# A change to a kernel

A Trainium2 kernel in raw Bass. Each change is traced through the code before it is run; then its result is given, and at the end why.

## The inputs

From the reference program:

~~~python
D_MODEL = 1024
BATCH = 1
SEQ = 1024
DEPTH = 1
DEC_BATCH = 8
DEC_SEQ = 8
PAST_LEN = 4096
PAGE_SIZE = 128
ATT_HEADS = 8
N_KV_HEADS = 2
HEAD_DIM = 64
ATT_WIDTH = ATT_HEADS * HEAD_DIM
ROPE_THETA = 500000.0
IDX_HEADS = 8
IDX_DIM = 64
TOPK_MAX = 256
Q_BLOCK = 128
GDN_HEADS = 4
GDN_DK = 128
GDN_DV = 128
GDN_WIDTH = GDN_HEADS * GDN_DV
GDN_CONV_DIM = 2 * GDN_HEADS * GDN_DK + GDN_WIDTH
CONV_K = 4
GDN_CHUNK = 64
MIX_WIDTH = ATT_WIDTH + GDN_WIDTH
D_FF = 2816
LN_EPS = 1e-5
NORM_EPS = 1e-6
DEEP_ALPHA = (2 * DEPTH) ** 0.25
DEEP_BETA = (8 * DEPTH) ** -0.25
SPLITS = (ATT_WIDTH, N_KV_HEADS * HEAD_DIM, N_KV_HEADS * HEAD_DIM, IDX_HEADS * IDX_DIM, IDX_DIM, IDX_HEADS,
          GDN_CONV_DIM, GDN_WIDTH, GDN_HEADS, GDN_HEADS)
IN_WIDTH = sum(SPLITS)
SPLIT_POINTS = tuple(int(s) for s in np.cumsum(SPLITS)[:-1])
kernel_name = 'dsa_gdn_macaron_deepnorm_step'
~~~

The reference program's inputs, by name, type and shape:

~~~text
x_prompt: float32 [1, 1024, 1024]
x_sample: float32 [8, 8, 1024]
cache_k: float32 [1, 320, 128, 2, 64]
cache_v: float32 [1, 320, 128, 2, 64]
cache_kidx: float32 [1, 320, 128, 64]
state_gdn: float32 [1, 8, 4, 128, 128]
state_conv: float32 [1, 8, 3, 1536]
page_table: int32 [8, 32]
ffn1_w_gate: float32 [1, 1024, 2816]
ffn1_w_up: float32 [1, 1024, 2816]
ffn1_w_down: float32 [1, 2816, 1024]
ln1_g: float32 [1, 1024]
ln1_b: float32 [1, 1024]
w_in: float32 [1, 1024, 3408]
conv_w: float32 [1, 4, 1536]
a_log: float32 [1, 4]
dt_bias: float32 [1, 4]
gdn_norm_w: float32 [1, 128]
w_o: float32 [1, 1024, 1024]
ln2_g: float32 [1, 1024]
ln2_b: float32 [1, 1024]
ffn2_w_gate: float32 [1, 1024, 2816]
ffn2_w_up: float32 [1, 1024, 2816]
ffn2_w_down: float32 [1, 2816, 1024]
ln3_g: float32 [1, 1024]
ln3_b: float32 [1, 1024]
~~~

## The kernel

This version passes the check below. Parts that the changes do not touch are left out, as marked.

~~~python
from contextlib import ExitStack
import numpy as np
import concourse.bass as bass
from concourse import mybir
F32 = mybir.dt.float32
F32R = mybir.dt.float32r
BF16 = mybir.dt.bfloat16
I32 = mybir.dt.int32
ALU = mybir.AluOpType
ACT = mybir.ActivationFunctionType
AX = mybir.AxisListType
P = 128
D = 1024
KT = D // P
PROMPT = 1024
DEC_B, DEC_T = 8, 8
SAMPLE = DEC_B * DEC_T
NT = PROMPT + SAMPLE
SLICES = 3
SL = 364
USED = (SL, SL, NT - 2 * SL)
TP = SLICES * SL
TILES = 9
# ... lines 24 to 27 left out
LN_EPS = 1e-5
NORM_EPS = 1e-6
def tile_width(t):
    return P if t < PROMPT // P else SAMPLE
def slices(t):
    return [slice(s * SL, (s + 1) * SL) for s in range(t)]
class Scope:
    def __init__(self, nc, ctx, name, side="left"):
        self.nc, self.ctx, self.name, self.side = nc, ctx, name, side
    def sb(self, name, shape, dt=F32):
        return self.ctx.enter_context(self.nc.sbuf_tensor(f"{self.name}_{name}", shape, dt, side=self.side))
    def ps(self, name, shape, dt=F32):
        return self.ctx.enter_context(self.nc.psum_tensor(f"{self.name}_{name}", shape, dt))
    def sem(self, name):
        return self.nc.alloc_semaphore(f"{self.name}_{name}")
class Named(dict):
    def __init__(self, sc):
        super().__init__()
        self.sc = sc
    def __missing__(self, name):
        self[name] = self.sc.sem(name)
        return self[name]
def three_pass(pe, out, w_hi, w_lo, x_hi, x_lo, ks, start=True, stop=True):
    last = None
    for n, k in enumerate(ks):
        for p, (w, x) in enumerate(((w_hi, x_hi), (w_hi, x_lo), (w_lo, x_hi))):
            for s in range(SLICES):
                last = pe.matmul(out[:, s, 0:USED[s]], w(k), x(k)[:, s * SL:s * SL + USED[s]],
                                 start=start and n == 0 and p == 0, stop=stop and n == len(ks) - 1 and p == 2)
    return last
def load_tokens(nc, x_prompt, x_sample, ident, res, x_hi, x_lo, raws, w_gate, w_up):
    with ExitStack() as ctx:
        sc = Scope(nc, ctx, "load")
        rows = sc.sb("rows", [P, 2, D])
        turned = sc.ps("turned", [P, 2, KT, P])
        rows_in = [sc.sem("rows_in0"), sc.sem("rows_in1")]
        turned_done, hi_done, lo_done, res_done, pads = (sc.sem(n) for n in (
            "turned_done", "hi_done", "lo_done", "res_done", "pads"))
        block = ctx.enter_context(nc.Block())
        @block.sync
        def _(sp):
            for t in range(TILES):
                w = tile_width(t)
                src = x_prompt[0, t * P:(t + 1) * P, :] if t < TILES - 1 else x_sample.rearrange("b t d -> (b t) d")
                if t >= 2:
                    sp.wait_ge(turned_done, t - 1)
                sp.dma_start(rows[0:w, t % 2, :], src).then_inc(rows_in[t % 2], 16)
        @block.gpsimd
        def _(pool):
            load_first(pool, raws, w_gate, w_up, sc.sem("first_in"))
# ... lines 78 to 90 left out
        def _(act):
            for t in range(TILES):
                w, c = tile_width(t), t * P
                act.wait_ge(turned_done, t + 1)
                act.activation(x_hi[:, :, c:c + w], turned[:, t % 2, :, 0:w], ACT.Copy).then_inc(hi_done, 1)
        @block.vector
        def _(dve):
            for buf in (x_hi, x_lo, res):
                dve.memset(buf[:, :, NT:TP].bitcast(F32) if buf is not res else buf[:, :, NT:TP], 0.0)
            for t in range(TILES):
                w, c = tile_width(t), t * P
                dve.wait_ge(hi_done, t + 1)
                dve.tensor_scalar(res[:, :, c:c + w], turned[:, t % 2, :, 0:w], ALPHA, None,
                                  ALU.mult).then_inc(res_done, 1)
                dve.tensor_tensor(x_lo[:, :, c:c + w], turned[:, t % 2, :, 0:w],
                                  x_hi[:, :, c:c + w].bitcast(F32), ALU.subtract).then_inc(lo_done, 1)
def first_weights(sc, name):
    return {k: sc.sb(f"{name}_raw_{k}", [P, 1024]) for k in "gu"}
def load_first(eng, raws, w_gate, w_up, sem):
    for kind, w in (("g", w_gate), ("u", w_up)):
# ... lines 111 to 116 stand in the diff
    return sum((u in POOL_SHIFTS) == own for u in range(t))
def halves_before(t, half, own):
    g = t // 3 * 3
# ... lines 120 to 126 stand in the diff
        row_mean = sc.sb("row_mean", [P, 2])
        eps, table = sc.sb("eps", [P, 1]), sc.sb("table", [P, 1])
        var = sc.sb("var", [P, TILES])
        raw = dict(raws, d=sc.sb("raw_d", [P, 1024]))
        res_scaled, pads_set = sc.sem("res_scaled"), sc.sem("pads_set")
        hi = {k: sc.sb(f"hi_{k}", [P, 1024], F32R) for k in "gu"}
        lo = {k: sc.sb(f"lo_{k}", [P, 1024], F32R) for k in "gu"}
        d_hi = sc.sb("hi_d", [P, 2, 1024], F32R)
        d_lo = sc.sb("lo_d", [P, 2, 1024], F32R)
        act_buf = sc.sb("hidden", [P, 2, TP])
        h_hi = sc.sb("h_hi", [P, 2, 2, TP], F32R)
        h_lo = sc.sb("h_lo", [P, 2, 2, TP], F32R)
        ps_a = sc.ps("ps_a", [P, SLICES, 512])
        ps_b = sc.ps("ps_b", [P, SLICES, 512])
# ... lines 141 to 146 stand in the diff
            own_rows = sc.sb("y_rows", [P, 2, D])
            y_rows = [own_rows[:, 0, :], own_rows[:, 1, :], raw["d"][:, :], raw["g"][:, :], raw["u"][:, :],
                      act_buf[:, 0, 0:D], act_buf[:, 1, 0:D], total[:, 0:D]]
            y_rows.append(y_rows[1])
        raw_in = {k: sc.sem(f"raw_in_{k}") for k in "gud"}
        whi_done = {k: sc.sem(f"whi_done_{k}") for k in "gud"}
        wlo_done = {k: sc.sem(f"wlo_done_{k}") for k in "gud"}
        gate_filled, up_filled, down_filled = (sc.sem(n) for n in ("gate_filled", "up_filled", "down_filled"))
        silu_done, mul_done, hhi_done, hlo_done, added_a, added_b = (sc.sem(n) for n in (
            "silu_done", "mul_done", "hhi_done", "hlo_done", "added_a", "added_b"))
        filled = {"g": gate_filled, "u": up_filled}
        block = ctx.enter_context(nc.Block())
        def weight_block(w, n):
            return w[0, :, bass.ts(n, P)].rearrange("(k p) f -> p k f", p=P)
        def load(eng, kind, n, first):
            if not first:
                eng.wait_ge(wlo_done[kind], n)
            if kind == "d":
                src = w_down[0, bass.ts(n, P), :]
                dst = raw["d"][:, :]
            else:
                src = weight_block(w_gate if kind == "g" else w_up, n)
                dst = raw[kind][:, :].rearrange("p (k f) -> p k f", k=KT)
            eng.dma_start(dst, src).then_inc(raw_in[kind], 16)
        @block.sync
        def _(sp):
# ... lines 173 to 175 left out
            for k, kind in enumerate("gu"):
                sp.wait_ge(wlo_done[kind], FB)
                sp.dma_start(raw[kind][:, :], w_down[0, bass.ts(FB - 2 + k, P), :]).then_inc(raw_in[kind], 16)
            if store is not None:
                column_load(sp, g_col[:, :], g_vec, s["shift_in"])
                sp.dma_start(b_row[:, :], b_vec.partition_broadcast(P)[:, 0, :]).then_inc(s["shift_in"], 16)
                for t in STORE_ORDER:
# ... lines 183 to 187 left out
                    dst = y_prompt[0, t * P:(t + 1) * P, :] if t < TILES - 1 else y_sample.rearrange("b t d -> (b t) d")
                    sp.dma_start(dst, y_rows[t][0:w, :]).then_inc(s["first_out" if t == 1 else "rows_out"], 16)
                sp.wait_ge(s["first_out"], 16)
                sp.wait_ge(s["rows_out"], 16 * (TILES - 1))
        @block.gpsimd
        def _(pool):
# ... lines 194 to 199 stand in the diff
                    pool.wait_ge(s["rows_act"], 2 * n + 2)
                    pool.tensor_tensor(y_rows[t], y_rows[t], b_row[:, :], ALU.add).then_inc(s["shifted"], 1)
        @block.tensor
        def _(pe):
            def gates(g, par, first=False):
                for fb in range(2):
# ... lines 206 to 211 left out
                    three_pass(pe, ps_a, lambda k: hi["g"][:, k * P:(k + 1) * P],
                               lambda k: lo["g"][:, k * P:(k + 1) * P],
                               lambda k: x_hi[:, k], lambda k: x_lo[:, k], range(KT)).then_inc(gate_filled, 1)
# ... lines 215 to 224 left out
            def residual_means(parts):
                for i in parts:
                    if i == 0:
                        pe.wait_ge(s["residual_summed"], KT - 1)
                    if i == 2:
                        pe.wait_ge(s["centred"], 1)
                    pe.matmul(stat[:, i % 2, 0:SL], ones_mean[:, :], total[:, cols[i]], start=True, stop=True
                              ).then_inc(s["mean_done"], 1)
            def turn(group, half):
# ... lines 234 to 425 left out
        def _(dve):
# ... lines 427 to 444 left out
            def centre(i):
                dve.wait_ge(s["mean_done"], i + 1)
                dve.tensor_tensor(res[:, :, cols[i]], res[:, :, cols[i]],
                                  stat[:, i % 2, 0:SL].unsqueeze(1).to_broadcast([P, KT, SL]),
                                  ALU.subtract).then_inc(s["centred"], 1)
            def sum_squares(m):
                dve.wait_ge(s["squared"], m + 1)
                if m >= 2:
                    dve.wait_ge(s["squares_summed"], m - 1)
                dve.tensor_tensor(total[:, :], total[:, :], act_buf[:, m % 2, :], ALU.add
                                  ).then_inc(s["squares_summed"], 1)
            def invert():
                dve.wait_ge(s["var_done"], 1)
                dve.tensor_copy(var[:, :], stat[:, 1, 0:TILES]).then_inc(s["var_copied"], 1)
# ... lines 459 to 537 left out
            for ps in (ps_a, ps_b):
                dve.memset(ps[:, SLICES - 1, USED[-1]:SL], 0.0).then_inc(pads_set, 1)
            weight_lo("g", 0)
            weight_lo("u", 0)
            dve.memset(eps[:, :], LN_EPS).then_inc(s["eps_set"], 1)
            for k in range(1, KT):
                if weigh:
                    dve.wait_ge(res_scaled, k + 1)
                if k >= 2:
                    dve.wait_ge(s["residual_summed"], k - 1)
                dve.tensor_tensor(total[:, :], res[:, 0, :] if k == 1 else total[:, :], res[:, k, :], ALU.add
                                  ).then_inc(s["residual_summed"], 1)
            per_chunk(dve, gates, down, lambda: down_lo(0))
# ... lines 551 to 727 stand in the diff
        s = Named(sc)
        block = ctx.enter_context(nc.Block())
        @block.sync
# ... lines 731 to 741 stand in the diff
                act.wait_ge(s["scaled"], k + 1)
                act.activation(x_hi[:, k, :], res[:, k, :], ACT.Identity, bias=gb[:, 1, k:k + 1]
                               ).then_inc(s["hi_done"], 1)
                act.activation(res[:, k, :], res[:, k, :], ACT.Identity, bias=gb[:, 1, k:k + 1]
                               ).then_inc(s["made"], 1)
        @block.vector
        def _(dve):
            def scale(k):
                dve.scalar_tensor_tensor(res[:, k, :], res[:, k, :], gb[:, 0, k:k + 1], rstd[:, :],
                                         ALU.mult, ALU.mult).then_inc(s["scaled"], 1)
            def low(k):
                dve.wait_ge(s["hi_done"], k + 1)
                dve.wait_ge(s["made"], k + 1)
                dve.tensor_tensor(x_lo[:, k, :], res[:, k, :], x_hi[:, k, :].bitcast(F32), ALU.subtract)
            dve.wait_ge(s["gb_in"], 32)
            scale(0)
            for k in range(1, KT):
                scale(k)
                low(k - 1)
            low(KT - 1)
HD = 64
# ... lines 763 to 765 left out
QKV_BLOCKS = 12
W_Q, W_K, W_V, W_QI, W_KI, W_WI, W_QKV, W_Z, W_BA = 0, 512, 640, 768, 1280, 1344, 1352, 2888, 3400
ROT = HD // 4
# ... lines 769 to 777 left out
def rope_tables():
    half = ROT // 2
# ... lines 780 to 788 left out
def index_work():
# ... lines 790 to 792 left out
    for c, pair in enumerate(pairs):
        for h in range(0, 8, 2):
            for part, head in ((0, h), (1, h + 1), (0, h + 1), (1, h)):
                t, lo, hi = pair[part]
                work.append((2 * c + part, t, head, lo, hi))
    return work
INDEX_FROM, INDEX_TO = 7, 12
# ... lines 800 to 808 left out
        first = (n - INDEX_FROM) * 16 + 2 * k
# ... lines 810 to 823 left out
    before = {}
# ... lines 825 to 829 left out
        sc = Scope(nc, ctx, "proj")
        raw = sc.sb("raw", [P, 2, 1024])
        w_hi = sc.sb("w_hi", [P, 2, 1024], F32R)
        w_lo = sc.sb("w_lo", [P, 2, 1024], F32R)
# ... lines 834 to 845 left out
        sq = sc.sb("sq", [P, 2, NT])
# ... lines 847 to 850 left out
        ps = [sc.ps("ps_a", [P, SLICES, 512]), sc.ps("ps_b", [P, SLICES, 512])]
# ... lines 852 to 857 left out
        rows = shared[0:27, TILES * P + TP:TILES * P + TP + QKV_BLOCKS * P]
# ... lines 859 to 862 left out
        block = ctx.enter_context(nc.Block())
        arrived, total, vec_blocks = [], [0, 0], [0]
        for n, (kind, _, parts) in enumerate(plan):
# ... lines 866 to 1056 left out
            def square(j):
                act.wait_ge(s["silu_done"], j + 1)
                if j >= 2:
                    act.wait_ge(s["spare_made"], before[("sum", j - 2)] + 1)
                act.activation(sq[:, j % 2, :], stage[:, j % 2, 0:NT], ACT.Square).then_inc(s["squared"], 1)
# ... lines 1062 to 1291 left out
        sc = Scope(nc, ctx, "delta")
# ... lines 1293 to 1305 left out
        block = ctx.enter_context(nc.Block())
        @block.sync
        def _(sp):
            for c in range(n_chunks):
                if c >= 2:
                    sp.wait_ge(s["turned"], c - 1)
                sp.dma_start(cur[:, c % 2], qkv_in[:, :, c * P:(c + 1) * P]).then_inc(s[f"staged{c % 2}"], 16)
            sp.wait_ge(s["state_done"], n_chunks)
            sp.dma_start(state_out, state[:, :, :]).then_inc(s["state_stored"], 16)
            sp.wait_ge(s["state_stored"], 16)
# ... lines 1316 to 1694 left out
    cols = slice(PROMPT, NT)
    upper, strict, causal_t, levels = masks
    with ExitStack() as ctx:
        sc = Scope(nc, ctx, "sdelta")
# ... lines 1699 to 1720 left out
        block = ctx.enter_context(nc.Block())
        state_rows = state[:, :, :, :].rearrange("p b h v -> p (b h) v")
        @block.sync
        def _(sp):
            sp.dma_start(cur[:, :, :], qkv_in[:, :, cols]).then_inc(s["staged"], 16)
            sp.dma_start(state_rows, state_in.rearrange("b h k v -> k (b h) v")).then_inc(s["state_loaded"], 16)
            sp.wait_ge(s["o_done"], 1)
            sp.dma_start(o_out, o[:, :, :].rearrange("p h v -> p (h v)")).then_inc(s["stored"], 16)
            for h in range(GH):
                sp.wait_ge(s["state_added"], h + 1)
                sp.dma_start(state_out[:, h].rearrange("b k v -> k b v"), state[:, :, h, :]).then_inc(s["stored"], 16)
            sp.wait_ge(s["stored"], 16 * (GH + 1))
        @block.gpsimd
        def _(pool):
            for dst, src in later_tables:
                pool.dma_start(dst, src).then_inc(s["later_in"], 16)
# ... lines 1737 to 1855 left out
                dve.tensor_tensor(dst[:, :, :], src[0:n], over_cols(scale, P), ALU.mult).then_inc(s["scaled"], 1)
# ... lines 1857 to 1931 left out
    _, numbers = nc.values_load_multi_w_load_instructions(pages[0:1, slot:slot + 4], engines=(engine,))
# ... lines 1933 to 1943 left out
        sc = Scope(nc, ctx, "ixs")
        raw = sc.sb("raw", [P, bufs, 4, P])
# ... lines 1946 to 1955 left out
        turned = sc.ps("turned", [P, 2, 512])
        dots = sc.ps("dots", [P, 2, 512])
        total = sc.ps("total", [P, 2, 512])
# ... lines 1959 to 1962 left out
        block = ctx.enter_context(nc.Block())
# ... lines 1964 to 1972 left out
        def _(sp):
            for n in range(total_steps):
                load_step(sp, mybir.EngineType.SP, "sp", n)
        @block.gpsimd
        def _(pool):
            for n in range(total_steps):
                load_step(pool, mybir.EngineType.Pool, "pool", n)
# ... lines 1980 to 2106 left out
    cols = []
    for _, w, total, eng in items:
        a = eng == "act"
        cols.append([w - TOPK + 1, 2 * TOPK - 1 - w, 2 if a else 1, -total if a else 0])
    table = np.broadcast_to(np.array(cols, np.float32).T[None], (P, 4, len(cols)))
# ... lines 2112 to 2121 left out
        self.table, self.bits = sc.sb(f"{name}_table", [P, 4, n]), sc.sb(f"{name}_bits", [P, TOP_BITS + n], I32)
        self.found, self.cand, self.hit, self.low, self.high = (
            sc.sb(f"{name}_{i}", [P, n], I32) for i in ("found", "cand", "hit", "low", "high"))
# ... lines 2125 to 2127 left out
        t, w, _, _ = self.items[i]
# ... lines 2129 to 2176 left out
        found, low, high, hit = (x[:, :] for x in (self.found, self.low, self.high, self.hit))
# ... lines 2178 to 2217 left out
        self.parts = sc.sb(f"{name}_parts", [P, 2 * ACT_PARTS])
# ... lines 2219 to 2252 left out
    for k, (n, a, _) in enumerate(slots):
# ... lines 2254 to 2259 left out
        sc = Scope(nc, ctx, "att")
        probs = sc.sb("probs", [P, 2, 2, PROMPT])
        probs_t = sc.sb("probs_t", [P, 2, 2, 8, P])
        peak, low = sc.sb("peak", [P, 4]), sc.sb("low", [P, 4])
# ... lines 2264 to 2272 left out
        turned = sc.ps("turned", [P, 2, 4, P])
# ... lines 2274 to 2276 left out
        block = ctx.enter_context(nc.Block())
# ... lines 2278 to 2280 left out
        def _(sp):
            for i, t in enumerate(order + [TILES - 1]):
                cols = slice(t * P, t * P + tile_width(t))
                sp.dma_start(q[:, :, cols], q_in[:, :, cols].rearrange("j p c -> p j c")).then_inc(s[f"q_in{i}"], 16)
            sp.wait_ge(s[f"q_in{TILES - 1}"], 16)
# ... lines 2286 to 2512 left out
def attend_sample(nc, ident, cache_k, cache_v, q_in, k_t, v_tok, sel_bf, pages, bias_s, mix_hi, mix_lo):
    pairs, chunks, bufs, lag = DEC_B // 2, PAGES // 4, 4, 10
    total = pairs * chunks
    owner = {0: ("sp", "sp", "act", "sp"), 1: ("act", "pool", "pool", "pool")}
    with ExitStack() as ctx:
        sc = Scope(nc, ctx, "ats")
# ... lines 2519 to 2529 left out
        low = sc.sb("low", [P, 2])
        sums = sc.sb("sums", [P, 2, chunks + 1])
        norm = sc.sb("norm", [P, 2])
        out = sc.sb("out", [P, 2, HD])
        turned = sc.ps("turned", [P, 2, 512])
# ... lines 2535 to 2540 left out
        block = ctx.enter_context(nc.Block())
# ... lines 2542 to 2577 left out
        def _(sp):
            for j in range(4):
                sp.dma_start(q[:, j, :], q_in[j, :, PROMPT:NT]).then_inc(s["q_in"], 16)
            load_all(sp, mybir.EngineType.SP, "sp")
        @block.gpsimd
        def _(pool):
            load_all(pool, mybir.EngineType.Pool, "pool")
# ... lines 2585 to 2729 left out
        def _(dve):
# ... lines 2731 to 2774 left out
            def scale(p):
# ... lines 2776 to 2784 left out
                for b2 in range(2):
                    for kv in range(2):
                        rows = slice(b2 * HD + kv * 32, b2 * HD + kv * 32 + 32)
                        ins = dve.tensor_scalar(out[rows, :, :],
# ... lines 2789 to 2791 left out
            def lo(p):
                dve.wait_ge(s["hi_done"], p + 1)
                for e in range(2):
                    ins = dve.tensor_tensor(mix_view(mix_lo, half(e), p), out_view(half(e), e),
                                            mix_view(mix_hi, half(e), p).bitcast(F32), ALU.subtract)
                ins.then_inc(s["lo_done"], 1)
            for it in range(total + lag + 4):
# ... lines 2799 to 2801 left out
                if p >= 1 and c == 0:
                    scale(p - 1)
                if 0 <= it - lag < total:
                    copy_probs(it - lag)
                if 0 <= it - 1 < total:
                    read_tops(it - 1)
# ... lines 2808 to 2820 stand in the diff
        def _(sp):
# ... lines 2822 to 2833 stand in the diff
            for par in range(2):
                pool.wait_ge(s[f"raw_in{par}"], 48)
            for m in range(KT):
# ... lines 2837 to 2855 stand in the diff
                act.wait_ge(s["res_in"], 16 * KT)
# ... lines 2857 to 2869 stand in the diff
                dve.memset(bank[:, SLICES - 1, USED[-1]:SL], 0.0).then_inc(s["pads_set"], 1)
# ... lines 2871 to 2889 stand in the diff
    t = {"ident": np.eye(P, dtype=np.float32), "ones": np.ones((P, P), np.float32),
         "ones_mean": np.full((P, P), 1.0 / D, np.float32)}
    t["cos"], t["sin"] = rope_tables()
# ... lines 2893 to 2908 left out
        sc = Scope(nc, ctx, name)
        s = Named(sc)
        block = ctx.enter_context(nc.Block())
        @block.sync
        def _(sp):
            for dst, src in pairs:
                sp.dma_start(dst, src).then_inc(s["in"], 16)
            sp.wait_ge(s["in"], 16 * len(pairs))
        @block.vector
        def _(dve):
            for buf in zeros:
                dve.memset(buf[:, :, :], 0.0)
            dve.wait_ge(s["in"], 16 * len(pairs))
            for dst, src in casts:
                dve.tensor_copy(dst, src)
def decoder_step(nc, a, t, out):
    def dram(name, shape):
        return nc.dram_tensor(name, shape, F32).ap()
    q_d, z_d = (dram(n, [4, P, NT]) for n in ("scratch_q", "scratch_z"))
    res_d = dram("scratch_res", [KT, P, TP])
    qkv_d = dram("scratch_qkv", [P, QKV_BLOCKS, NT])
    o_d = dram("scratch_o", [TILES, P, GH * P])
    items_p, items_s = top_items()
# ... lines 2932 to 2937 stand in the diff
        with ExitStack() as keep:
            with ExitStack() as c1:
                m = Scope(nc, c1, "first")
                x_hi = m.sb("x_hi", [P, KT, TP], F32R)
                x_lo = m.sb("x_lo", [P, KT, TP], F32R)
                with ExitStack() as c2:
                    res = Scope(nc, c2, "first").sb("res", [P, KT, TP])
                    raws = first_weights(Scope(nc, c2, "first"), "ffn1")
                    rstd = Scope(nc, c2, "first").sb("rstd", [P, TP])
                    rstd_tok = Scope(nc, c2, "first").sb("rstd_tok", [P, TILES])
                    with nc.cleanup_on_exit():
                        load_tokens(nc, a["x_prompt"], a["x_sample"], ident, res, x_hi, x_lo, raws,
# ... lines 2950 to 2956 stand in the diff
                k_t, ki_t = r.sb("k_t", [P, TP]), r.sb("ki_t", [P, TP])
                v_tok = r.sb("v_tok", [P, TILES, P])
                wi_tok = r.sb("wi_tok", [P, TILES, 8])
# ... lines 2960 to 2976 left out
            with ExitStack() as c2:
# ... lines 2978 to 2982 left out
                squares = b.sb("squares", [P, TILES, GH])
                with ExitStack() as c3:
# ... lines 2985 to 3025 left out
                    mix_hi = m.sb("mix_hi", [P, KT, TP], F32R)
                    mix_lo = m.sb("mix_lo", [P, KT, TP], F32R)
                    q = Scope(nc, c3, "att").sb("q", [P, 4, NT])
                    with nc.cleanup_on_exit():
                        attend_prompt(nc, ident[:, :], ident_bf[:, :], later_bf[:, :], q, k_t, v_tok, top_s,
                                      bias_p, bias_s, mix_hi, mix_lo, a["gdn_norm_w"], q_d, z_d, o_d, squares)
                with nc.cleanup_on_exit():
                    attend_sample(nc, ident[:, :], a["cache_k"].rearrange("l n p k d -> l n p (k d)"),
                                  a["cache_v"].rearrange("l n p k d -> l n p (k d)"), q_d, k_t, v_tok, sel_bf, pages,
                                  bias_s, mix_hi, mix_lo)
        with ExitStack() as c2:
# ... lines 3037 to 3047 stand in the diff
                    store=(a["ln3_g"][0], a["ln3_b"], out["y_prompt"], out["y_sample"]))
_INS = ["x_prompt", "x_sample", "cache_k", "cache_v", "cache_kidx", "state_gdn", "state_conv", "page_table",
        "ffn1_w_gate", "ffn1_w_up", "ffn1_w_down", "ln1_g", "ln1_b", "w_in", "conv_w", "a_log", "dt_bias",
        "gdn_norm_w", "w_o", "ln2_g", "ln2_b", "ffn2_w_gate", "ffn2_w_up", "ffn2_w_down", "ln3_g", "ln3_b"]
_OUTS = {"y_prompt": (1, 1024, 1024), "y_sample": (8, 8, 1024), "k_prompt": (1, 1, 1024, 2, 64),
# ... lines 3053 to 3068 left out
~~~

## The check

Each version is built for the chip and then run in the instruction-level simulator with its race detector on. The run must end, and the outputs must be finite and agree with the reference within bounds. A version can fail by a data race, a semaphore race, a deadlock, NaN or inf, wrong values, a read of memory that it has not written, or a refusal by the build. The simulator fills memory that was never written with NaN and refuses most reads of bytes that still belong to an earlier tile.

## Change 1, to the kernel above

~~~diff
--- before.py
+++ after.py
@@ -111,6 +111,10 @@
         eng.dma_start(raws[kind][:, :].rearrange("p (k f) -> p k f", k=KT),
                       w[0, :, 0:P].rearrange("(k p) f -> p k f", p=P)).then_inc(sem, 16)
     eng.wait_ge(sem, 32)
+def mixed_rows(k):
+    if k >= 4:
+        return [(slice(0, P), slice(k * P, (k + 1) * P))]
+    return [(slice(a * 64, a * 64 + 64), slice(a * 256 + k * 64, a * 256 + k * 64 + 64)) for a in range(2)]
 POOL_SHIFTS = (0, 3)
 STORE_ORDER = (1, 2, 0, 4, 5, 3, 6, 7, 8)
 def rows_before(t, own):
@@ -120,7 +124,7 @@
     group = [u for u in range(g, g + 3) if (u in POOL_SHIFTS) == own]
     return 2 * rows_before(g, own) + half * len(group) + group.index(t)
 def ffn(nc, name, w_gate, w_up, w_down, res, x_hi, x_lo, raws, ident, ones_mean, rstd_tok, rstd=None, weigh=False,
-        store=None):
+        store=None, row_means=None):
     with ExitStack() as ctx:
         sc = Scope(nc, ctx, name)
         total = sc.sb("total", [P, TP])
@@ -141,6 +145,9 @@
         stat = sc.ps("stat", [P, 2, 512])
         cols = slices(SLICES)
         s = Named(sc)
+        if row_means is not None:
+            w_rows, w_means = row_means
+            row_buf = sc.sb("row_buf", [P, D])
         if store is not None:
             g_vec, b_vec, y_prompt, y_sample = store
             g_col, b_row = sc.sb("g_col", [P, KT]), sc.sb("b_row", [P, D])
@@ -194,6 +201,23 @@
             load(pool, "d", 0, True)
             with pool.Fori(1, FB - 2) as n:
                 load(pool, "d", n, False)
+            if row_means is not None:
+                for k in range(KT):
+                    if k >= 1:
+                        pool.wait_ge(s["rows_meant"], k)
+                    parts = mixed_rows(k)
+                    for dst, src in parts:
+                        pool.dma_start(row_buf[dst, :], w_rows[0, src, :]).then_inc(s["rows_loaded"], 16)
+                    pool.wait_ge(s["rows_loaded"], 16 * sum(len(mixed_rows(j)) for j in range(k + 1)))
+                    width = D // 2
+                    while width >= 1:
+                        out = row_buf[:, 0:width] if width > 1 else w_means[:, k:k + 1]
+                        ins = pool.tensor_tensor(out, row_buf[:, 0:width], row_buf[:, width:2 * width], ALU.add)
+                        ins.then_inc(s["rows_folded"], 1)
+                        pool.wait_ge(s["rows_folded"], k * 10 + 11 - width.bit_length())
+                        width //= 2
+                    pool.tensor_scalar(w_means[:, k:k + 1], w_means[:, k:k + 1], 1.0 / D, None, ALU.mult
+                                       ).then_inc(s["rows_meant"], 1)
             if store is not None:
                 pool.wait_ge(s["shift_in"], 32)
                 for n, t in enumerate(POOL_SHIFTS):
@@ -551,177 +575,7 @@
 def column_load(eng, dst, vec, sem):
     with eng.bass.allow_non_contiguous_dma(reason="a kilobyte or so of scales"):
         eng.dma_start(dst, vec.rearrange("(k p) -> p k", p=P)).then_inc(sem, 16)
-def norm(nc, name, g, b, ident, ones_mean, res, x_hi, x_lo, resid_out=None, early=None, store=None):
-    with ExitStack() as ctx:
-        sc = Scope(nc, ctx, name)
-        gb = sc.sb("gb", [P, 2, KT])
-        sq = sc.sb("sq", [P, 2, KT, SL])
-        eps = sc.sb("eps", [P, 1])
-        table = sc.sb("table", [P, 1])
-        rstd = sc.sb("rstd", [P, SLICES, SL])
-        mean = sc.ps("mean", [P, SLICES, 512])
-        var = sc.ps("var", [P, 2, 512])
-        if store is not None:
-            turned = sc.ps("turned", [P, 3, 4, P])
-            rows = sc.sb("rows", [P, 3, D])
-        s = Named(sc)
-        block = ctx.enter_context(nc.Block())
-        cols = slices(SLICES)
-        last_slice = [((t + 1) * P - 1 if t < TILES - 1 else NT - 1) // SL for t in range(TILES)]
-        @block.sync
-        def _(sp):
-            column_load(sp, gb[:, 0, :], g[0], s["gb_in"])
-            column_load(sp, gb[:, 1, :], b[0], s["gb_in"])
-            if resid_out is not None:
-                for i in range(SLICES):
-                    for h in range(2):
-                        sp.wait_ge(s["made"], KT * i + 4 * h + 4)
-                        sp.dma_start(resid_out[4 * h:4 * h + 4, :, cols[i]].rearrange("k p c -> p k c"),
-                                     res[:, 4 * h:4 * h + 4, cols[i]]).then_inc(s["res_out"], 16)
-                sp.wait_ge(s["res_out"], 32 * SLICES)
-            if early is not None:
-                early(sp, s["early_in"])
-            if store is not None:
-                y_prompt, y_sample = store
-                for t in range(TILES):
-                    w = tile_width(t)
-                    dst = (y_prompt[0, t * P:(t + 1) * P, :] if t < TILES - 1
-                           else y_sample.rearrange("b t d -> (b t) d"))
-                    sp.wait_ge(s["copied"], 2 * t + 2)
-                    sp.dma_start(dst, rows[0:w, t % 3, :]).then_inc(s[f"out_done{t % 3}"], 16)
-                for r in range(3):
-                    sp.wait_ge(s[f"out_done{r}"], 16 * ((TILES - r + 2) // 3))
-        @block.tensor
-        def _(pe):
-            def means(i):
-                for k in range(KT):
-                    last = pe.matmul(mean[:, i, 0:SL], ones_mean[:, :], res[:, k, cols[i]],
-                                     start=k == 0, stop=k == KT - 1)
-                last.then_inc(s["mean_done"], 1)
-            def variances(i):
-                pe.wait_ge(s["squared"], i + 1)
-                if i >= 2:
-                    pe.wait_ge(s["std_done"], i - 1)
-                for k in range(KT):
-                    last = pe.matmul(var[:, i % 2, 0:SL], ones_mean[:, :], sq[:, i % 2, k, :],
-                                     start=k == 0, stop=k == KT - 1)
-                last.then_inc(s["var_done"], 1)
-            def turn(i):
-                for t in range(TILES):
-                    if last_slice[t] != i:
-                        continue
-                    w = tile_width(t)
-                    pe.wait_ge(s["made"], KT * (i + 1))
-                    for half in range(2):
-                        n = 2 * t + half
-                        if n >= 3:
-                            pe.wait_ge(s["copied"], n - 2)
-                        for k in range(4):
-                            last = pe.transpose(turned[0:w, n % 3, k, :], res[:, half * 4 + k, t * P:t * P + w],
-                                                ident[:, :])
-                        last.then_inc(s["turned_done"], 1)
-            means(0)
-            means(1)
-            variances(0)
-            means(2)
-            variances(1)
-            variances(2)
-            if store is not None:
-                for i in range(SLICES):
-                    turn(i)
-        @block.scalar
-        def _(act):
-            def square(i):
-                act.wait_ge(s["centred"], i + 1)
-                if i >= 2:
-                    act.wait_ge(s["var_done"], i - 1)
-                act.activation(sq[:, i % 2, :, :], res[:, :, cols[i]], ACT.Square).then_inc(s["squared"], 1)
-            def root(i):
-                act.wait_ge(s["var_done"], i + 1)
-                act.activation(rstd[:, i, :], var[:, i % 2, 0:SL], ACT.Sqrt, bias=eps[:, :]
-                               ).then_inc(s["std_done"], 1)
-            def shift(i, h):
-                act.wait_ge(s["squared"], i + 1)
-                act.wait_ge(s["scaled"], 2 * i + h + 1)
-                for k in range(4 * h, 4 * h + 4):
-                    act.activation(res[:, k, cols[i]], res[:, k, cols[i]], ACT.Identity, scale=gb[:, 0, k:k + 1],
-                                   bias=gb[:, 1, k:k + 1]).then_inc(s["made"], 1)
-                if x_hi is not None:
-                    act.wait_ge(s["made"], KT * i + 4 * h + 4)
-                    act.activation(x_hi[:, 4 * h:4 * h + 4, cols[i]], res[:, 4 * h:4 * h + 4, cols[i]], ACT.Copy
-                                   ).then_inc(s["hi_done"], 1)
-            act.wait_ge(s["eps_set"], 1)
-            act.activation(table[:, :], eps[:, :], ACT.Sqrt)
-            square(0)
-            square(1)
-            root(0)
-            act.wait_ge(s["gb_in"], 32)
-            shift(0, 0)
-            shift(0, 1)
-            square(2)
-            root(1)
-            shift(1, 0)
-            root(2)
-            shift(1, 1)
-            shift(2, 0)
-            shift(2, 1)
-        @block.vector
-        def _(dve):
-            def centre(i):
-                dve.wait_ge(s["mean_done"], i + 1)
-                dve.tensor_tensor(res[:, :, cols[i]], res[:, :, cols[i]],
-                                  mean[:, i, 0:SL].unsqueeze(1).to_broadcast([P, KT, SL]),
-                                  ALU.subtract).then_inc(s["centred"], 1)
-            def invert(i):
-                dve.wait_ge(s["std_done"], i + 1)
-                dve.reciprocal(rstd[:, i, :], rstd[:, i, :]).then_inc(s["inverted"], 1)
-            def scale(i):
-                dve.wait_ge(s["inverted"], i + 1)
-                dve.wait_ge(s["squared"], i + 1)
-                dve.wait_ge(s["centred"], i + 1)
-                for h in range(2):
-                    r = res[:, 4 * h:4 * h + 4, cols[i]]
-                    dve.tensor_tensor(r, r, rstd[:, i, :].unsqueeze(1).to_broadcast([P, 4, SL]), ALU.mult
-                                      ).then_inc(s["scaled"], 1)
-            def low(i, h):
-                if x_hi is not None:
-                    dve.wait_ge(s["hi_done"], 2 * i + h + 1)
-                    dve.wait_ge(s["made"], KT * i + 4 * h + 4)
-                    x = slice(4 * h, 4 * h + 4)
-                    dve.tensor_tensor(x_lo[:, x, cols[i]], res[:, x, cols[i]], x_hi[:, x, cols[i]].bitcast(F32),
-                                      ALU.subtract)
-            def copy(i):
-                for t in range(TILES):
-                    if store is None or last_slice[t] != i:
-                        continue
-                    w = tile_width(t)
-                    for half in range(2):
-                        n = 2 * t + half
-                        dve.wait_ge(s["turned_done"], n + 1)
-                        if t >= 3:
-                            dve.wait_ge(s[f"out_done{t % 3}"], 16 * (t // 3))
-                        dve.tensor_copy(rows[0:w, t % 3, half * 512:half * 512 + 512].rearrange(
-                            "p (k f) -> p k f", k=4), turned[0:w, n % 3, :, :]).then_inc(s["copied"], 1)
-            dve.memset(eps[:, :], LN_EPS).then_inc(s["eps_set"], 1)
-            centre(0)
-            centre(1)
-            invert(0)
-            scale(0)
-            centre(2)
-            low(0, 0)
-            low(0, 1)
-            invert(1)
-            scale(1)
-            copy(0)
-            low(1, 0)
-            invert(2)
-            scale(2)
-            low(1, 1)
-            copy(1)
-            low(2, 0)
-            low(2, 1)
-            copy(2)
-def apply_norm(nc, name, g, b, rstd, res, x_hi, x_lo, resid_out):
+def apply_norm(nc, name, g, b, rstd, res, x_hi, x_lo, resid_out=None, early=None):
     with ExitStack() as ctx:
         sc = Scope(nc, ctx, name)
         gb = sc.sb("gb", [P, 2, KT])
@@ -731,11 +585,14 @@
         def _(sp):
             column_load(sp, gb[:, 0, :], g[0], s["gb_in"])
             column_load(sp, gb[:, 1, :], b[0], s["gb_in"])
-            for k in range(0, KT, 2):
-                sp.wait_ge(s["made"], k + 2)
-                sp.dma_start(resid_out[k:k + 2].rearrange("k p c -> p k c"), res[:, k:k + 2, :]
-                             ).then_inc(s["res_out"], 16)
-            sp.wait_ge(s["res_out"], 16 * KT // 2)
+            if early is not None:
+                early(sp, s["early_in"])
+            if resid_out is not None:
+                for k in range(0, KT, 2):
+                    sp.wait_ge(s["made"], k + 2)
+                    sp.dma_start(resid_out[k:k + 2].rearrange("k p c -> p k c"), res[:, k:k + 2, :]
+                                 ).then_inc(s["res_out"], 16)
+                sp.wait_ge(s["res_out"], 16 * KT // 2)
         @block.scalar
         def _(act):
             for k in range(KT):
@@ -2808,13 +2665,17 @@
                 p, c = divmod(it - lag - 3, chunks)
                 if p >= 1 and c == 0:
                     lo(p - 1)
-def mixer_output(nc, w_o, res_in, mix_hi, mix_lo, res):
+def mixer_output(nc, w_o, w_means, ident, ones_mean, res_in, mix_hi, mix_lo, res, rstd_tok, rstd):
     with ExitStack() as ctx:
         sc = Scope(nc, ctx, "wo")
         raw = sc.sb("raw", [P, 2, 1024])
         w_hi = sc.sb("w_hi", [P, 2, 1024], F32R)
         w_lo = sc.sb("w_lo", [P, 2, 1024], F32R)
+        total, sq = sc.sb("total", [P, TP]), sc.sb("sq", [P, 2, TP])
+        eps, table, var = sc.sb("eps", [P, 1]), sc.sb("table", [P, 1]), sc.sb("var", [P, TILES])
         ps = [sc.ps("ps_a", [P, SLICES, 512]), sc.ps("ps_b", [P, SLICES, 512])]
+        stat = sc.ps("stat", [P, 2, 512])
+        cols = slices(SLICES)
         s = Named(sc)
         block = ctx.enter_context(nc.Block())
         @block.sync
@@ -2822,12 +2683,12 @@
             for m in range(KT):
                 if m >= 2:
                     sp.wait_ge(s["lo_made"], m - 1)
-                dst, cols = raw[:, m % 2, :].rearrange("p (k f) -> p k f", k=KT), slice(m * P, (m + 1) * P)
+                dst, part = raw[:, m % 2, :].rearrange("p (k f) -> p k f", k=KT), slice(m * P, (m + 1) * P)
                 for a in range(2):
                     sp.dma_start(dst[a * HD:(a + 1) * HD, 0:4, :],
-                                 w_o[0, a * 4 * HD:(a + 1) * 4 * HD, cols].rearrange("(k p) f -> p k f", p=HD)
+                                 w_o[0, a * 4 * HD:(a + 1) * 4 * HD, part].rearrange("(k p) f -> p k f", p=HD)
                                  ).then_inc(s[f"raw_in{m % 2}"], 16)
-                sp.dma_start(dst[:, 4:KT, :], w_o[0, 8 * HD:, cols].rearrange("(k p) f -> p k f", p=P)
+                sp.dma_start(dst[:, 4:KT, :], w_o[0, 8 * HD:, part].rearrange("(k p) f -> p k f", p=P)
                              ).then_inc(s[f"raw_in{m % 2}"], 16)
         @block.gpsimd
         def _(pool):
@@ -2837,19 +2698,60 @@
                 pool.dma_start(res[:, m, :], res_in[m]).then_inc(s["res_in"], 16)
         @block.tensor
         def _(pe):
+            def block_of(m):
+                pe.wait_ge(s["lo_made"], m + 1)
+                if m >= 2:
+                    pe.wait_ge(s["added"], m - 1)
+                hi = lambda k: w_hi[:, m % 2, k * P:(k + 1) * P]
+                lo = lambda k: w_lo[:, m % 2, k * P:(k + 1) * P]
+                if m < KT - 1:
+                    three_pass(pe, ps[m % 2], hi, lo, lambda k: mix_hi[:, k], lambda k: mix_lo[:, k], range(KT)
+                               ).then_inc(s["filled"], 1)
+                    return
+                for i in range(SLICES):
+                    c = slice(i * SL, i * SL + USED[i])
+                    for k in range(KT):
+                        for p, (w, x) in enumerate(((hi, mix_hi), (hi, mix_lo), (lo, mix_hi))):
+                            last = pe.matmul(ps[1][:, i, 0:USED[i]], w(k), x[:, k, c],
+                                             start=k == 0 and p == 0, stop=k == KT - 1 and p == 2)
+                    last.then_inc(s["slice_filled"], 1)
+            def residual_means(parts):
+                for i in parts:
+                    if i == 0:
+                        pe.wait_ge(s["residual_summed"], KT - 1)
+                    if i == 2:
+                        pe.wait_ge(s["centred"], 1)
+                    pe.matmul(stat[:, i % 2, 0:SL], ones_mean[:, :], total[:, cols[i]], start=True, stop=True
+                              ).then_inc(s["mean_done"], 1)
+            def variances():
+                for part, squares in ((0, total), (1, sq[:, 1])):
+                    if part == 0:
+                        pe.wait_ge(s["stat_cleared"], 1)
+                        pe.wait_ge(s["squares_summed"], KT - 2)
+                    else:
+                        pe.wait_ge(s["last_squared"], SLICES)
+                    for t in range(TILES):
+                        w = tile_width(t)
+                        last = pe.matmul(stat[0:w, part, t:t + 1],
+                                         squares[:, t * P:t * P + w], ones_mean[:, 0:1], start=True, stop=True)
+                    last.then_inc(s["var_done"], 1)
+                pe.wait_ge(s["inverted"], 1)
+                pe.wait_ge(s["added"], KT - 1)
+                flat = ps[0][:, :, :].rearrange("p s c -> p (s c)")
+                for t in range(TILES):
+                    w = tile_width(t)
+                    last = pe.transpose(flat[:, t * P:t * P + w], rstd_tok[0:w, t:t + 1].to_broadcast([w, P]),
+                                        ident[0:w, 0:w])
+                last.then_inc(s["spread"], 1)
             pe.wait_ge(s["mix_padded"], 1)
             pe.wait_ge(s["pads_set"], 2)
-            def pair(i, first=False):
-                for par in range(2):
-                    pe.wait_ge(s["lo_made"], i * 2 + par + 1)
-                    if not first:
-                        pe.wait_ge(s["added"], i * 2 + par - 1)
-                    three_pass(pe, ps[par], lambda k: w_hi[:, par, k * P:(k + 1) * P],
-                               lambda k: w_lo[:, par, k * P:(k + 1) * P], lambda k: mix_hi[:, k],
-                               lambda k: mix_lo[:, k], range(KT)).then_inc(s["filled"], 1)
-            pair(0, first=True)
-            with pe.Fori(1, KT // 2) as i:
-                pair(i)
+            for m in range(KT):
+                block_of(m)
+                if m == 1:
+                    residual_means((0, 1))
+                if m == 2:
+                    residual_means((2,))
+            variances()
         @block.scalar
         def _(act):
             def scale_residual():
@@ -2857,13 +2759,35 @@
                 for k in range(KT):
                     act.activation(res[:, k, :], res[:, k, :], ACT.Copy, scale=ALPHA
                                    ).then_inc(s["res_scaled"], 1)
+            def square(m):
+                act.wait_ge(s["centred"], SLICES)
+                act.wait_ge(s["added"], m + 1)
+                if m >= 3:
+                    act.wait_ge(s["squares_summed"], m - 2)
+                act.activation(total[:, :] if m == 0 else sq[:, m % 2, :], res[:, m, :], ACT.Square
+                               ).then_inc(s["squared"], 1)
             for m in range(KT):
                 if m == 2:
                     scale_residual()
+                if m >= 5:
+                    square(m - 5)
+                act.wait_ge(s["rows_centred"], m + 1)
                 act.wait_ge(s[f"raw_in{m % 2}"], 48 * (m // 2 + 1))
                 if m >= 2:
                     act.wait_ge(s["filled"], m - 1)
                 act.activation(w_hi[:, m % 2, :], raw[:, m % 2, :], ACT.Copy).then_inc(s["hi_made"], 1)
+            for m in range(KT - 5, KT - 1):
+                square(m)
+            act.wait_ge(s["eps_set"], 1)
+            act.wait_ge(s["squares_summed"], KT - 3)
+            for i in range(SLICES):
+                act.wait_ge(s["slice_added"], i + 1)
+                act.activation(sq[:, 1, cols[i]], res[:, KT - 1, cols[i]], ACT.Square).then_inc(s["last_squared"], 1)
+            act.activation(table[:, :], eps[:, :], ACT.Sqrt)
+            act.wait_ge(s["var_added"], 1)
+            act.activation(var[:, :], var[:, :], ACT.Sqrt, bias=eps[:, :]).then_inc(s["rooted"], 1)
+            act.wait_ge(s["spread"], 1)
+            act.activation(rstd[:, 512:NT], ps[0][:, :, :].rearrange("p s c -> p (s c)")[:, 512:NT], ACT.Copy)
         @block.vector
         def _(dve):
             for bank in ps:
@@ -2871,19 +2795,78 @@
             for mix in (mix_hi, mix_lo):
                 ins = dve.memset(mix[:, :, NT:TP].bitcast(F32), 0.0)
             ins.then_inc(s["mix_padded"], 1)
+            dve.memset(eps[:, :], LN_EPS).then_inc(s["eps_set"], 1)
+            def centre_rows(m):
+                dve.wait_ge(s[f"raw_in{m % 2}"], 48 * (m // 2 + 1))
+                r = raw[:, m % 2, :].rearrange("p (k f) -> p k f", k=KT)
+                dve.tensor_tensor(r, r, w_means[:, :].unsqueeze(2).to_broadcast([P, KT, P]), ALU.subtract
+                                  ).then_inc(s["rows_centred"], 1)
             def low(m):
                 dve.wait_ge(s["hi_made"], m + 1)
+                dve.wait_ge(s["rows_centred"], m + 1)
                 dve.tensor_tensor(w_lo[:, m % 2, :], raw[:, m % 2, :], w_hi[:, m % 2, :].bitcast(F32),
                                   ALU.subtract).then_inc(s["lo_made"], 1)
+            def centre(i):
+                dve.wait_ge(s["mean_done"], i + 1)
+                dve.tensor_tensor(res[:, :, cols[i]], res[:, :, cols[i]],
+                                  stat[:, i % 2, 0:SL].unsqueeze(1).to_broadcast([P, KT, SL]),
+                                  ALU.subtract).then_inc(s["centred"], 1)
+            def sum_squares(m):
+                dve.wait_ge(s["squared"], m + 1)
+                if m >= 2:
+                    dve.wait_ge(s["squares_summed"], m - 1)
+                dve.tensor_tensor(total[:, :], total[:, :], sq[:, m % 2, :], ALU.add
+                                  ).then_inc(s["squares_summed"], 1)
+            centre_rows(0)
+            centre_rows(1)
             low(0)
             low(1)
-            dve.wait_ge(s["res_scaled"], KT)
+            for k in range(1, KT):
+                dve.wait_ge(s["res_scaled"], k + 1)
+                if k >= 2:
+                    dve.wait_ge(s["residual_summed"], k - 1)
+                dve.tensor_tensor(total[:, :], res[:, 0, :] if k == 1 else total[:, :], res[:, k, :], ALU.add
+                                  ).then_inc(s["residual_summed"], 1)
             for m in range(KT):
+                r = res[:, m, :].rearrange("p (s c) -> p s c", s=SLICES)
+                if m == KT - 1:
+                    sum_squares(4)
+                    sum_squares(5)
+                    dve.wait_ge(s["mean_done"], SLICES)
+                    dve.memset(stat[:, :, 0:TILES], 0.0).then_inc(s["stat_cleared"], 1)
+                    for i in range(SLICES):
+                        dve.wait_ge(s["slice_filled"], i + 1)
+                        dve.tensor_tensor(r[:, i, :], r[:, i, :], ps[1][:, i, 0:SL], ALU.add
+                                          ).then_inc(s["slice_added"], 1)
+                    continue
                 dve.wait_ge(s["filled"], m + 1)
-                r = res[:, m, :].rearrange("p (s c) -> p s c", s=SLICES)
+                if m == 2:
+                    dve.wait_ge(s["centred"], 2)
                 dve.tensor_tensor(r, r, ps[m % 2][:, :, 0:SL], ALU.add).then_inc(s["added"], 1)
                 if m + 2 < KT:
+                    centre_rows(m + 2)
                     low(m + 2)
+                if m == 1:
+                    dve.wait_ge(s["added"], 2)
+                    centre(0)
+                    centre(1)
+                if m == 2:
+                    dve.wait_ge(s["added"], 3)
+                    centre(2)
+                    dve.wait_ge(s["centred"], SLICES)
+                for n in {5: (1,), 6: (2, 3)}.get(m, ()):
+                    sum_squares(n)
+            sum_squares(6)
+            dve.wait_ge(s["var_done"], 1)
+            dve.tensor_copy(var[:, :], stat[:, 0, 0:TILES]).then_inc(s["var_copied"], 1)
+            dve.wait_ge(s["var_copied"], 1)
+            dve.wait_ge(s["var_done"], 2)
+            dve.tensor_tensor(var[:, :], var[:, :], stat[:, 1, 0:TILES], ALU.add).then_inc(s["var_added"], 1)
+            dve.wait_ge(s["rooted"], 1)
+            dve.reciprocal(rstd_tok[:, :], var[:, :]).then_inc(s["inverted"], 1)
+            dve.memset(rstd[:, NT:TP], 0.0)
+            dve.wait_ge(s["spread"], 1)
+            dve.tensor_copy(rstd[:, 0:512], ps[0][:, 0, :])
 def shape_tables():
     i = np.arange(P)
     later = i[None, :] > i[:, None]
@@ -2932,6 +2915,7 @@
     with ExitStack() as ctx:
         sc = Scope(nc, ctx, "main")
         ident, ones, ones_mean = (sc.sb(n, [P, P]) for n in ("ident", "ones", "ones_mean"))
+        wo_means = sc.sb("wo_means", [P, KT])
         with nc.cleanup_on_exit():
             load_constants(nc, "tables", [(ident[:, :], t["ident"]), (ones[:, :], t["ones"]),
                                           (ones_mean[:, :], t["ones_mean"])])
@@ -2950,7 +2934,7 @@
                                     a["ffn1_w_gate"], a["ffn1_w_up"])
                     with nc.cleanup_on_exit():
                         ffn(nc, "ffn1", a["ffn1_w_gate"], a["ffn1_w_up"], a["ffn1_w_down"], res, x_hi, x_lo,
-                            raws, ident, ones_mean, rstd_tok, rstd=rstd)
+                            raws, ident, ones_mean, rstd_tok, rstd=rstd, row_means=(a["w_o"], wo_means))
                     with nc.cleanup_on_exit():
                         apply_norm(nc, "ln1", a["ln1_g"], a["ln1_b"], rstd, res, x_hi, x_lo, res_d)
                 r = Scope(nc, keep, "main", side="right")
@@ -3037,11 +3021,14 @@
             res = Scope(nc, c2, "second").sb("res", [P, KT, TP])
             raws = first_weights(Scope(nc, c2, "second"), "ffn2")
             rstd_tok = Scope(nc, c2, "second").sb("rstd_tok", [P, TILES])
+            spread = ExitStack()
+            rstd = Scope(nc, spread, "second").sb("rstd", [P, TP])
             with nc.cleanup_on_exit():
-                mixer_output(nc, a["w_o"], res_d, mix_hi, mix_lo, res)
+                mixer_output(nc, a["w_o"], wo_means, ident, ones_mean, res_d, mix_hi, mix_lo, res, rstd_tok, rstd)
             with nc.cleanup_on_exit():
-                norm(nc, "ln2", a["ln2_g"], a["ln2_b"], ident, ones_mean, res, mix_hi, mix_lo,
-                     early=lambda eng, sem: load_first(eng, raws, a["ffn2_w_gate"], a["ffn2_w_up"], sem))
+                apply_norm(nc, "ln2", a["ln2_g"], a["ln2_b"], rstd, res, mix_hi, mix_lo,
+                           early=lambda eng, sem: load_first(eng, raws, a["ffn2_w_gate"], a["ffn2_w_up"], sem))
+            spread.close()
             with nc.cleanup_on_exit():
                 ffn(nc, "ffn2", a["ffn2_w_gate"], a["ffn2_w_up"], a["ffn2_w_down"], res, mix_hi, mix_lo,
                     raws, ident, ones_mean, rstd_tok, weigh=True,
~~~

### Trace

1. Hunks in order.
- `mixed_rows(k)`: row slices of `w_o`.
- `ffn`: argument `row_means`; `row_buf` [P, 1024]; Pool loop on `rows_loaded`, `rows_folded`, `rows_meant`, writing `w_means`.
- `norm` deleted; `apply_norm` takes optional `resid_out` and `early`.
- `mixer_output`: new `total`, `sq`, `eps`, `table`, `var`, `stat` (2 banks); `cols` in the sync body renamed `part`; PE unrolled, last block by slice; ACT squares and root; DVE row centring, residual centring, square sums, `rstd`.
- `decoder_step`: `wo_means` [P, 8], a `spread` stack holding `rstd`, new calls.

2. Do the means match the weight layout? The load puts row a*256 + k*64 + p in partition a*64 + p for k < 4. `mixed_rows` gives the same: dst a*64, src a*256 + k*64. For k >= 4 the load row is 512 + (k-4)*128 + p = k*128 + p, again the same. `row_buf` is filled in all 128 partitions.

3. Pool fold. k=0: two DMAs, wait 32. k=3: wait 128. k=4: 144. k=7: 192. Do two DMAs on one semaphore let a partial count pass? The wait is for the full sum of everything issued, and the next k issues only after `rows_meant` >= k, so no later increment can fill in. Widths 512 to 1 have bit lengths 10 to 1, so the waits are k*10+1 to k*10+10, ten increments per k. Each fold waits on the previous. The width-1 fold writes `w_means[:, k:k+1]`, scaled by 1/1024 after its wait. All operands are SBUF. The reader is in a later block.

4. Space. ffn1: total 4368, raw_d 4096, hi/lo/d_hi/d_lo 32768, hidden 8736, h_hi+h_lo 34944, small 52, row_buf 4096 = 89060. x_hi, x_lo, res 104832, raws 8192, rstd 4368, rstd_tok 36, main 1568: total 208056. The SBUF page gives about 208 KiB. ffn2: 84964 + 32 + 4096 + 8192 + 113060 + 1568 = 211912, only 32 above before, with about 900 left for padding; `spread.close()` frees `rstd` first. Mixer PSUM: 3 + 3 + 2 = 8 banks exactly. Fits.

5. Mixer start. DVE: `centre_rows(0)`, `(1)` wait `raw_in` 48; ACT waits `rows_centred` 1 and 2 before `w_hi`; `low(0)`, `low(1)` follow `hi_made`. ACT at m=2 scales `res` after `res_in` 128; Pool issues those loads after both `raw_in` reach 48. DVE sums k=1..7 on `res_scaled` k+1, giving `residual_summed` 7. Is there a cycle with `centre_rows(2)`? ACT scales before waiting for `rows_centred` 3, so none.

6. PE: blocks 0 and 1, then `residual_means((0, 1))` at `residual_summed` 7. DVE m=0: `filled` 1, add, `centre_rows(2)` (96 on `raw_in0`, load released by `lo_made` 1), `low(2)`. m=1: add, then `added` 2, `centre(0)`, `centre(1)`. PE block 2 needs `lo_made` 3 and `added` 1; then mean 2 waits `centred` 1 before overwriting stat bank 0. DVE m=2: `filled` 3, `centred` 2, add, `added` 3, `centre(2)`, `centred` 3. `centre(0)` subtracts the residual mean from blocks that already hold mixer terms; the subtraction is linear, and the centred weight rows make the mixer term zero-mean, so this is equivalent.

7. Does the DVE read of `stat` meet a PE write in the same bank? Means 0 and 1 use banks 0 and 1; mean 2 goes to bank 0 while `centre(1)` may read bank 1. The PSUM page forbids same-bank meetings; none occurs.

8. Weights in the middle and at the end. ACT m=5: `square(0)` needs `centred` 3 and `added` 1, writes `total`; `centred` 3 implies `mean_done` 3, so PE has finished reading `total`. Then `filled` 4. DVE at that time wants `hi_made` 6 after add m=3, so `filled` 4 has been met. m=6: `square(1)`, `filled` 5. m=7: `square(2)`, `filled` 6. `low(7)` after add m=5 has those. `w_lo` reuse is ordered by `hi_made`, whose ACT write waited on `filled`.

9. Square sums. DVE m=5: `sum_squares(1)`, count 1. m=6: 2 and 3, count 3. m=7: 4 and 5, count 5; after the slices 6, count 6 = KT-2. ACT `square(3)` waits count 1 (`sq[1]` read by sum 1), `(4)` 2, `(5)` 3, `(6)` 4 with `added` 7. At m=7 DVE needs `squared` 5 and 6: these require counts 2 and 3, already reached at m=6. Can the last squares overwrite `sq[1]` early? `squares_summed` >= KT-3 = 5 means sum 5 has read it. Closed.

10. Last block. PE waits `lo_made` 8, `added` 6, so `ps[1]` was drained at m=5. Each slice has its own bank and its own start at k=0, p=0; DVE reads bank i while PE writes bank i+1. Slice 2 reads columns 0:364; 360:364 were zeroed and matmuls stop at 360. `filled` ends at 7, and its largest wait is 7.

11. Variances. `stat_cleared` follows `mean_done` 3 and the waited `centred` 3. Part 0 waits sum count 6 and writes bank 0; part 1 waits `last_squared` 3 and writes bank 1 while DVE copies bank 0. Column t uses start=True each time; the PSUM page says first_mm clears bits, not data, so earlier columns survive. Partitions 64:128 of column 8 hold the memset zero, and root with eps is finite. `var_copied`, `var_added`, `rooted`, `inverted` chain the rest.

12. Spread. PE waits `inverted` and `added` 7, so `ps[0]`'s last reader is done. Nine transposes write columns 0:1088, each inside one bank (tiles 0–3, 4–7, 8), F32 in and out. Does any reader touch unwritten or shared banks? DVE takes bank 0 (0:512), ACT 512:1088, both after `spread`. `rstd[:, NT:TP]` is memset, so all 1092 columns are defined.

13. `apply_norm` for ln2: `gb_in` 32 met by two column loads; `early` is the same `load_first` call with its own semaphore; skipping `resid_out` removes the only `made` waits of SP. `res`, `rstd` come from the previous block. DVE `low` still waits `hi_done` and `made`. Deleting `norm` leaves no call to it in the printed lines; ln3 goes through `ffn`'s store.

14. Weighing: counts, banks and buffers agree on every path followed. The riskiest new access is the rewrite of `sq[:, 1]` by the last slice squares, closed by `act.wait_ge(s["squares_summed"], KT - 3)`. The remaining doubt is the tight ffn2 space (32 bytes more) and legality of the broadcast transpose operand, whose ffn counterpart is in left-out lines. The forecast is a pass.

Verdict before the run: it passes the check (chance of passing: 86 in 100).

### Result

The version passed the check. It also gave the right result on a Trainium2 chip.

## Why change 1 passed

A near version failed with a data race:

~~~text
RaceCondition: Single-core race (core 0)
READ(second_res) without proper synchronization with prior op WRITE(second_res) which is DVE instruction #1971, but this READ is only synchronized with DVE instructions through #1969.
Prior Instruction I-21581 : DVE TensorTensor wait:S[wo_mean_done]>=1 out=[dt.float32@second_res_set:[[8736, 128], [1092, 8], [1, 364]]] in=[dt.float32@second_res_set:[[8736, 128], [1092, 8], [1, 364]], dt.float32@wo_stat_set:[[1024, 128], [0, 8], [1, 364]]] op=AluOpType.subtract  update:S[wo_centred]++1
[cut]
~~~

From that version to this one:

~~~diff
--- before.py
+++ after.py
@@ -2770,6 +2770,6 @@
                 if m == 2:
                     scale_residual()
-                if m >= 4:
-                    square(m - 4)
+                if m >= 5:
+                    square(m - 5)
                 act.wait_ge(s["rows_centred"], m + 1)
                 act.wait_ge(s[f"raw_in{m % 2}"], 48 * (m // 2 + 1))
@@ -2777,5 +2777,5 @@
                     act.wait_ge(s["filled"], m - 1)
                 act.activation(w_hi[:, m % 2, :], raw[:, m % 2, :], ACT.Copy).then_inc(s["hi_made"], 1)
-            for m in range(KT - 4, KT - 1):
+            for m in range(KT - 5, KT - 1):
                 square(m)
             act.wait_ge(s["eps_set"], 1)
@@ -2831,5 +2831,6 @@
                 r = res[:, m, :].rearrange("p (s c) -> p s c", s=SLICES)
                 if m == KT - 1:
-                    sum_squares(m - 2)
+                    sum_squares(4)
+                    sum_squares(5)
                     dve.wait_ge(s["mean_done"], SLICES)
                     dve.memset(stat[:, :, 0:TILES], 0.0).then_inc(s["stat_cleared"], 1)
@@ -2840,4 +2841,6 @@
                     continue
                 dve.wait_ge(s["filled"], m + 1)
+                if m == 2:
+                    dve.wait_ge(s["centred"], 2)
                 dve.tensor_tensor(r, r, ps[m % 2][:, :, 0:SL], ALU.add).then_inc(s["added"], 1)
                 if m + 2 < KT:
@@ -2852,8 +2855,7 @@
                     centre(2)
                     dve.wait_ge(s["centred"], SLICES)
-                if m >= 5:
-                    sum_squares(m - 4)
-            sum_squares(KT - 4)
-            sum_squares(KT - 2)
+                for n in {5: (1,), 6: (2, 3)}.get(m, ()):
+                    sum_squares(n)
+            sum_squares(6)
             dve.wait_ge(s["var_done"], 1)
             dve.tensor_copy(var[:, :], stat[:, 0, 0:TILES]).then_inc(s["var_copied"], 1)
~~~

The tightest place is the DVE add at m=2. `centre(0)` and `centre(1)` rewrite columns of all eight blocks of `res`, and the next add on the same engine reads `res[:, 2, :]`. The line that keeps it right is `dve.wait_ge(s["centred"], 2)`.

The near version lacked that line. Its message names the write: a DVE subtract into `second_res` that waits for `wo_mean_done` >= 1, which is `centre(0)`, #1971. The reader is cut off, but the printed code leaves only that add: `centre(1)` and `centre(2)` read other columns, and the ACT squares wait for `centred` 3. The number fits: `low(3)` waits for `centre_rows(3)`, so with one number per instruction DVE is known to be finished only through #1969. The deciding rule is in the message: program order on the vector engine does not make a read after a write safe without a wait or an explicit drain.

The near version also held a cycle behind the race (not run). With `if m >= 4: square(m - 4)`, ACT at m=4 waits for `centred` 3 before the fifth `hi_made`. DVE at m=2 needs that increment in `low(4)` before it reaches `centre(2)`. `if m >= 5: square(m - 5)` removes this: the fifth `w_hi` is written before `square(0)`. Its square sums could not finish either (not run): before `sum_squares(5)` it calls only `sum_squares` 1 and 2, yet that call waits for `squares_summed` 4, and square 3 is never added. The passing version has none of these faults.

The trace in hindsight. The forecast was right. Step 6 decided it: it runs m=2 as "`filled` 3, `centred` 2, add", the order that closes the race, but it does not ask what the wait guards against. Step 8 puts `square(0)` at ACT m=5, which avoids the cycle, without testing `low(4)` against `centre(2)`. The counts recompute: 208056 and 211912 bytes, about 900 left, sums at 1, 3, 5 and 6. Step 14 names the rewrite of `sq[:, 1]` as riskiest; the near run points to the add after centring. The pass settles both doubts left open there, the ffn2 space and the broadcast transpose operand. Step 13 on remaining calls to `norm`, and the space totals of step 4, rested partly on left-out lines.

To carry over. Where a change puts an in-place rewrite of a whole buffer between accumulating adds on the vector engine, check that a wait that covers the rewrite, or an explicit drain, comes before the next add. Check too that another engine's wait for that rewrite does not sit ahead of work the rewriting engine needs first.
